# A change to a kernel

A Trainium2 kernel in Tile for eight cores. Each change is traced through the code before it is run; then its result is given, and at the end why.

## The inputs

From the reference program:

~~~python
D_MODEL = 2048
BATCH = 1
SEQ = 256
DEPTH = 2
CHUNK = 64
N_EVEN = (DEPTH + 1) // 2
N_ODD = DEPTH // 2
A_HEADS = 8
A_DK = 128
A_DV = 128
A_CONV = 4
B_GROUPS = 8
B_DG = 128
B_BLOCK = 128
A_QK = A_HEADS * A_DK
A_V = A_HEADS * A_DV
B_W = B_GROUPS * B_DG
A_QKV = 2 * A_QK + A_V
IN_COLS = A_QKV + A_V + 2 * A_HEADS + 2 * B_W
MIX_W = A_V + B_W
C_WIDTH = 31
D_FF = 4 * D_MODEL
EPS = 1e-6
kernel_name = "hybrid_deltanet_gmlp_conformer_block"
_drawn_inputs = setup_float32
def setup_float32(seed: int = 0) -> dict:
    key = jax.random.key(0)
    ks = iter(jax.random.split(key, 40))
    def nrm(shape, scale):
        return jax.random.normal(next(ks), shape, jnp.float32) * scale
    def gain(shape):
        return 1.0 + nrm(shape, 0.05)
    dt = jnp.exp(jax.random.uniform(next(ks), (N_EVEN, A_HEADS), jnp.float32,
                                    np.log(1e-3), np.log(1e-1)))
    return {
        "x": nrm((BATCH, SEQ, D_MODEL), 1.0),
        "e_norm": gain((N_EVEN, D_MODEL)),
        "e_w_in": nrm((N_EVEN, D_MODEL, IN_COLS), D_MODEL ** -0.5),
        "e_conv_w": nrm((N_EVEN, A_CONV, A_QKV), A_CONV ** -0.5),
        "e_a_log": jnp.log(jax.random.uniform(next(ks), (N_EVEN, A_HEADS), jnp.float32, 1.0, 16.0)),
        "e_dt_bias": dt + jnp.log(-jnp.expm1(-dt)),
        "e_o_norm": gain((N_EVEN, A_DV)),
        "e_ln_g": gain((N_EVEN, B_W)),
        "e_ln_b": nrm((N_EVEN, B_W), 0.02),
        "e_w_s": nrm((N_EVEN, B_GROUPS, B_BLOCK, B_BLOCK), B_BLOCK ** -0.5),
        "e_b_s": gain((N_EVEN, B_GROUPS, B_BLOCK)),
        "e_w_out": nrm((N_EVEN, MIX_W, D_MODEL), MIX_W ** -0.5),
        "o_norm": gain((N_ODD, D_MODEL)),
        "o_pw1": nrm((N_ODD, D_MODEL, 2 * D_MODEL), D_MODEL ** -0.5),
        "o_pw1_b": nrm((N_ODD, 2 * D_MODEL), 0.02),
        "o_dw": nrm((N_ODD, C_WIDTH, D_MODEL), C_WIDTH ** -0.5),
        "o_dw_b": nrm((N_ODD, D_MODEL), 0.02),
        "o_ln_g": gain((N_ODD, D_MODEL)),
        "o_ln_b": nrm((N_ODD, D_MODEL), 0.02),
        "o_pw2": nrm((N_ODD, D_MODEL, D_MODEL), D_MODEL ** -0.5),
        "o_pw2_b": nrm((N_ODD, D_MODEL), 0.02),
        "f_norm": gain((DEPTH, D_MODEL)),
        "f_w1": nrm((DEPTH, D_MODEL, D_FF), D_MODEL ** -0.5),
        "f_w2": nrm((DEPTH, D_FF, D_MODEL), D_FF ** -0.5),
        "final_norm": gain((D_MODEL,)),
    }
def setup_float32(seed=0):
    import zlib
    import numpy as np
    out = dict(_drawn_inputs(seed))
    spreads = {}
    factors = {'e_ln_g': 3.197,
     'e_ln_b': 8.0,
     'e_b_s': 2.762,
     'o_norm': 3.056,
     'o_pw1_b': 6.868,
     'o_dw_b': 4.007,
     'o_ln_g': 2.755,
     'o_ln_b': 8.0,
     'o_pw2_b': 5.099,
     'e_o_norm': 4.338}
    for name, (base, spread) in spreads.items():
        noise = np.random.default_rng([zlib.crc32(name.encode()), seed]).standard_normal(out[name].shape)
        drawn = base * np.exp(spread * noise) if base else spread * noise
        out[name] = __import__('jax').numpy.asarray(drawn.astype(out[name].dtype))
    for name, factor in factors.items():
        out[name] = (out[name] * factor).astype(out[name].dtype)
    return out
def setup_inputs():
    return {k: jnp.asarray(v).astype(jnp.bfloat16) for k, v in setup_float32(0).items()}
~~~

## The kernel

This version passes the check below. Parts that the changes do not touch are left out, as marked.

~~~python
from concourse import mybir, bass
import concourse.tile as tile
ALL = [list(range(8))]
ALU = mybir.AluOpType
AF = mybir.ActivationFunctionType
BF = mybir.dt.bfloat16
F32 = mybir.dt.float32
D = 2048
EPS = 1e-6
NEG = -30000.0
RSQRT2 = 0.7071067811865476
def input_shard_spec():
    c = ("core_a", "core_b", "hbm")
    return {
# ... lines 15 to 22 left out
        "o_dw_b": (None, c),
        "o_ln_g": (None, c),
        "o_ln_b": (None, c),
        "o_pw2_b": (None, c),
        "o_norm": (None, c),
        "f_norm": (None, c),
        "o_dw": (None, None, c),
        "e_a_log": (None, c),
        "e_dt_bias": (None, c),
        "final_norm": (c,),
    }
def kernel(tc, ins, outs):
    with tc.sbuf_pool(name="const", bufs=1) as cp, \
# ... lines 36 to 39 left out
        Kern(tc, ins, outs, cp, wp, ap, pp).run()
class Kern:
    def __init__(self, tc, ins, outs, cp, wp, ap, pp):
        self.tc, self.nc, self.ins, self.outs = tc, tc.nc, ins, outs
        self.cp, self.wp, self.ap, self.pp = cp, wp, ap, pp
        pass
    def big(self, name, dt=F32, n=512):
        return self.pp.tile([128, n], dt, name=name, tag="mm", bufs=4)
    def small(self, name, shape, dt=F32):
        return self.pp.tile(shape, dt, name=name, tag="sm", bufs=3)
    def t(self, shape, dt, name, bufs=2):
        return self.tp.tile(shape, dt, name=name, tag=name, bufs=bufs)
    def mm(self, out, lhsT, rhs, start=True, stop=True):
        self.lastmm = self.nc.tensor.matmul(out, lhsT=lhsT, rhs=rhs, start=start, stop=stop)
    def epoch(self, key, bufs):
        if self.cm is not None:
            self.cm.__exit__(None, None, None)
            self.cm = None
        if key is not None:
# ... lines 59 to 61 left out
    def bcast(self, dst, src, pat="R p f -> S p R f", a2a=False):
        r = self.free.pop(0)
        kw = {"rearrange": pat} if a2a else {"repeat": pat}
        n = self.cc.remote_dma_broadcast_einops(dst, src, remote_sem=r, **kw)
        self.cc.wait_inc(r, n, acquire=[dst])
    def warm(self, n, cols=512):
        for _ in range(n):
            self.mm(self.wps[:, 0:cols], self.idb[:], self.onesb[:, 0:1].broadcast_to([128, cols]))
    def powm(self, dst, src):
        n = src.shape[-1]
        self.nc.gpsimd.tensor_tensor(dst, src, self.mhalf[:, 0:n], ALU.pow)
    def run(self):
        nc, ap = self.nc, self.ap
        self.pidv = nc.vector.partition_id()
        self.cm = None
        self.S = [{} for _ in range(2)]
        self.consts()
        self.loads()
        for h, d in enumerate(self.S):
            d["mixall"] = ap.tile([128, 8, 256], BF, name=f"mixall{h}", tag=f"xA{h}")
            d["x1"] = ap.tile([128, 8, 256], BF, name=f"x1{h}", tag=f"xB{h}")
            d["st1"] = ap.tile([8, 128], F32, name=f"st1{h}", tag=f"st{h}")
        self.epoch(1, [d[k][:] for k in ("mixall", "x1", "st1") for d in self.S])
        with self.tc.sbuf_pool(name="tmpe", bufs=2) as self.tp:
            self.xprep()
            self.inproj()
            self.even()
        with self.tc.sbuf_pool(name="tmpl", bufs=2, reuse_waits="tile") as self.tp:
            self.dwd = self.tp.tile([128, 62, 128], BF, name="dwd", bufs=1)
            self.dwn = 0
            self.late()
    def epoch2(self):
        ap = self.ap
        bufs = []
        for h, d in enumerate(self.S):
            d["recv"] = ap.tile([128, 8, 256], BF, name=f"rcv0{h}", tag=f"rcv{h}")
            d["xc"] = ap.tile([128, 8, 258], BF, name=f"xc{h}", tag=f"xC{h}")
            d["stc"] = ap.tile([8, 128], F32, name=f"stc{h}")
            d["lnst"] = ap.tile([8, 256], F32, name=f"lnst{h}")
            d["z"] = ap.tile([128, 8, 256], BF, name=f"z{h}", tag=f"xA{h}")
            d["x3"] = ap.tile([128, 8, 256], BF, name=f"x3{h}", tag=f"xB{h}")
            d["st3"] = ap.tile([8, 128], F32, name=f"st3{h}", tag=f"st{h}")
            bufs += [d[k][:] for k in ("recv", "xc", "stc", "lnst", "z", "x3", "st3")]
        self.epoch(2, bufs)
    def epoch3(self):
        ap = self.ap
        bufs = []
        for h, d in enumerate(self.S):
            d["recv"] = ap.tile([128, 8, 256], BF, name=f"rcv1{h}", tag=f"rcv{h}")
            d["fall"] = ap.tile([128, 8, 258], BF, name=f"fall{h}", tag=f"xC{h}")
            bufs += [d[k][:] for k in ("recv", "fall")]
        self.epoch(3, bufs)
    def late(self):
        A, B = 0, 1
        self.out_mm(A, 0, {8: [lambda: self.pull(1)]})
        self.out_mm(A, 1)
        self.out_post(A)
        self.spread_x(A, "x1", "f_norm", 0)
        self.out_mm(B, 0)
        self.out_mm(B, 1, {8: [lambda: self.pull(1)]})
        self.spread_st(A, "st1")
# ... lines 123 to 129 stand in the diff
        self.cols_mlp(A, "st1")
        self.dgrow_mlp(A)
        self.mlp_w1(0, B, 1)
        self.rows_mlp(A)
        self.epoch2()
        for q in range(4):
            self.mlp_w2(0, A, q)
            if q == 0:
                self.cols_mlp(B, "st1")
                self.dgrow_mlp(B)
            if q == 1:
                self.rows_mlp(B)
        self.a2a(A)
        for q in range(4):
            self.mlp_w2(0, B, q)
            if q == 0:
                self.pull(2)
            if q == 1:
                self.sum0_mm(A)
                self.sum0_post(A)
                self.spread_x(A, "xc", "o_norm", 0)
            if q == 2:
                self.spread_st(A, "stc")
                self.pull(1)
        self.a2a(B)
        self.pw1m(A, (2, 3))
        self.cols_c(A)
        self.pull(2)
        self.pw1m(A, (0,))
        self.glu_rb(A)
        self.pw1m(A, (1,))
        self.glu_g(A)
        self.sum0_mm(B)
        self.glu_a(A)
        self.sum0_post(B)
        self.spread_x(B, "xc", "o_norm", 0)
        self.warm(1)
        self.dwconv(A, 0)
        self.spread_st(B, "stc")
        self.dwconv(A, 1, {12: [lambda: self.pull(1)]})
        self.pw1m(B, (2,))
        self.ln_stats(A)
        self.pw1m(B, (3,), {6: [lambda: self.pull(3)]})
# ... lines 173 to 193 stand in the diff
        self.ln_b(B)
        self.mlp_w1(1, A, 0, {1: [lambda: self.pull(2)], 2: [
            lambda: self.pw2_mm(B, 0), lambda: self.pw2_mm(B, 1), lambda: self.pw2_post(B), lambda: self.spread_x(B, "x3", "f_norm", 2)]})
        self.mlp_w1(1, A, 1, {1: [lambda: self.spread_st(B, "st3"), lambda: self.pull(5)]})
        self.epoch3()
        self.tok(A)
        self.tok(B)
        self.mlp_w1(1, B, 0)
        self.cols_mlp(A, "st3")
        self.cols_mlp(B, "st3")
        self.mlp_w1(1, B, 1)
        for q in range(4):
            self.mlp_w2(1, A, q)
        self.a2a(A)
        for q in range(4):
            self.mlp_w2(1, B, q)
        self.a2a(B)
        self.sum1(A)
        self.warm(7)
        self.sum1(B)
        self.finish(A)
        self.finish(B)
        self.epoch(None, None)
    def consts(self):
        nc, cp = self.nc, self.cp
        g = nc.gpsimd
        def sel(out, op, fill, base, pat, cm, in_=None):
            g.affine_select(out=out, in_=in_ if in_ is not None else out, pattern=pat, compare_op=op,
                            fill=fill, base=base, channel_multiplier=cm)
        self.mhalf = cp.tile([128, 4], F32, name="mhalf")
        g.memset(self.mhalf[:], -0.5)
        self.idb = cp.tile([128, 128], BF, name="idb")
# ... lines 226 to 245 left out
        def bd(n, nm):
            m = cp.tile([128, 128], BF, name=nm)
# ... lines 248 to 255 left out
        sel(self.bdd[:, 1], ALU.is_ge, 0.0, -1, [[1, 128]], -1, in_=self.bd8[:])
        self.bd64 = bd(64, "bd64")
        self.invd = cp.tile([8, 2], F32, name="invd")
        g.memset(self.invd[:, 0:1], 1.0 / D)
        g.memset(self.invd[:, 1:2], -1.0 / D)
        self.wps = self.pp.tile([128, 512], F32, name="wps", bufs=1)
    def masks(self):
        nc, cp = self.nc, self.cp
        self.bdo = cp.tile([128, 2, 128], BF, name="bdo")
        nc.vector.tensor_tensor(self.bdo[:, 0], self.bd64[:], self.bd8[:], ALU.subtract)
        nc.vector.tensor_scalar(self.bdo[:, 1], self.bd64[:], -1.0, -1.0, ALU.mult, ALU.add)
    def dma(self, out, in_, behind=None):
        i = self.nc.sync.dma_start(out=out, in_=in_)
        if behind is not None:
            self.dep(i, behind)
        return i
    def dep(self, i, j):
        self.tc.add_manual_dep(i.ins, j.ins.name, mybir.DependencyInfo(
            mybir.DependencyClass.Sync, mybir.DependencyReason.DATA), reason="pace")
    def gate(self):
        self.behind = self.lastmm
    def paced(self, out, in_):
        i = self.dma(out, in_, self.flight[-2] if len(self.flight) > 1 else None)
        if self.behind is not None:
            self.dep(i, self.behind)
            self.behind = None
        self.flight.append(i)
        return i
    def loads(self):
        nc, ins, cp, wp, ap = self.nc, self.ins, self.cp, self.wp, self.ap
        pid = self.pids = nc.sync.partition_id()
        self.flight = []
# ... lines 288 to 297 stand in the diff
        self.dma(P[16:112, :], ins["e_conv_w"][0].rearrange("k (r p) -> (k r) p", p=128))
        self.dma(P[112:113, :], ins["e_o_norm"][:, :])
        self.dma(self.xs[1], x[0, 128:256, :])
        wba = self.wba = wp.tile([128, 16, 16], BF, name="wba")
        self.dma(wba[:], win[0, :, 4096:4112].rearrange("(k p) c -> p k c", p=128))
        adt = self.adt = cp.tile([128, 2], BF, name="adt")
        self.dma(adt[:, 0:1], ins["e_a_log"][0:1, 0:1].broadcast_to([128, 1]))
        self.dma(adt[:, 1:2], ins["e_dt_bias"][0:1, 0:1].broadcast_to([128, 1]))
        winA = wp.tile([128, 4, 16, 128], BF, name="winA", tag="winA")
        winB = wp.tile([128, 2, 16, 128], BF, name="winB", tag="winB")
        slots = [winA[:, i] for i in range(4)] + [winB[:, i] for i in range(2)]
        def blk(base):
            w = slots.pop(0)
            self.dma(w, win[0, :, bass.ds(pid * 128 + base, 128)].rearrange("(k p) c -> p k c", p=128))
            return w
        self.wk = blk(1024)
        self.wq = blk(0)
        self.wv = blk(2048)
        self.ws = cp.tile([128, 128], BF, name="ws")
        self.dma(self.ws[:], ins["e_w_s"][0, 0])
        self.bs = cp.tile([1, 128], BF, name="bs")
        self.dma(self.bs[:], ins["e_b_s"][0])
        self.lg = cp.tile([128, 128], BF, name="lg")
        self.dma(self.lg[:], ins["e_ln_g"][:, :].broadcast_to([128, 128]))
        self.lb = cp.tile([128, 128], BF, name="lb")
        self.dma(self.lb[:], ins["e_ln_b"][:, :].broadcast_to([128, 128]))
        self.wvr = blk(5136)
        self.xo = ap.tile([128, 2, 256], BF, name="xo")
# ... lines 326 to 340 stand in the diff
            self.paced(w[:], ins["e_w_out"][0].rearrange("(k p) c -> p k c", p=128)[:, i * 8:i * 8 + 8])
            wout.append(w)
# ... lines 343 to 362 stand in the diff
        for _ in range(n):
            next(self.later)
    def chunks(self):
        yield from self.load_w1(0)
        yield from self.load_w2(0)
        yield from self.load_pw1()
        yield from self.load_pw2()
        yield from self.load_w1(1)
        yield from self.load_w2(1)
    def load_pw1(self):
        pw1 = self.wp.tile([128, 16, 512], BF, name="pw1", tag="winA")
        self.pw1 = lambda k, m: pw1[:, k, m * 128:(m + 1) * 128]
        pv = self.ins["o_pw1"][0].rearrange("(k p) c -> p k c", p=128)
        for j in (1, 0):
            for i in range(2):
                self.paced(pw1[:, i * 8:i * 8 + 8, j * 256:(j + 1) * 256],
                           pv[:, i * 8:i * 8 + 8, bass.ds(self.pids * 256 + 2048 * j, 256)])
                yield
    def load_pw2(self):
        pw2 = self.wp.tile([128, 16, 256], BF, name="pw2", tag="winB")
        self.pw2 = lambda k, m: pw2[:, k, m * 128:(m + 1) * 128]
        v = self.ins["o_pw2"][0].rearrange("(k p) c -> p k c", p=128)
        for i in range(2):
            self.paced(pw2[:, i * 8:i * 8 + 8], v[:, i * 8:i * 8 + 8])
            yield
    def load_w1(self, l):
        v = self.ins["f_w1"][l].rearrange("(k p) c -> p k c", p=128)
        ch = self.w1[l] = [None] * 4
        for c in range(4):
            w = ch[c] = self.wp.tile([128, 16, 256], BF, name=f"w1_{l}{c}", tag=f"w1_{c}")
            for i in range(2):
                self.paced(w[:, i * 8:i * 8 + 8], v[:, i * 8:i * 8 + 8, c * 256:(c + 1) * 256])
                yield
    def load_w2(self, l):
        v = self.ins["f_w2"][l].rearrange("(k p) c -> p k c", p=128)
        ch = self.w2[l] = [None] * 8
# ... lines 399 to 402 left out
    def pc(self, name, i=0):
        r = self.pidx[name] + i
        return self.pcol[:, r:r + 1]
    def xprep(self):
        nc, ap = self.nc, self.ap
        V = nc.vector
# ... lines 409 to 413 left out
        jk = [ap.tile([128, 8, 258], BF, name=f"junk{h}", tag=f"xC{h}")[:].rearrange("p a b -> p (a b)")[:, 0:D] for h in range(2)]
        pidv = self.pidv
        self.warm(3)
        sss = []
        for h in range(2):
            ss = self.t([128, 1], F32, "ss")
            nc.scalar.activation(jk[h], self.xs[h], AF.Square, accum_out=ss[:])
            sss.append(ss)
# ... lines 422 to 425 left out
        for h in range(2):
            for q in range(2):
                ps = self.big(f"xtp{h}{q}", BF, 1024)
# ... lines 429 to 431 left out
                if q == 1:
                    s1 = self.t([128, 1], F32, "ss1")
                    V.tensor_scalar(s1[:], sss[h][:], 1.0 / D, EPS, ALU.mult, ALU.add)
                    self.powm(rcol[:, h:h + 1], s1[:])
                nv = 5 if (h, q) == (1, 1) else 8
                dst = self.xT[:, q * 8:q * 8 + 8, h * 128:(h + 1) * 128]
                for j in range(nv, 8):
                    nc.scalar.activation(dst[:, j], ps[:, j * 128:(j + 1) * 128], AF.Copy, scale=self.pcol[:, q * 8 + j:q * 8 + j + 1])
                V.tensor_tensor(
                    dst[:, 0:nv], ps[:, 0:nv * 128].rearrange("p (a b) -> p a b", b=128),
                    self.pcol[:, q * 8:q * 8 + nv].unsqueeze(2).broadcast_to([128, nv, 128]), ALU.mult)
                if (h, q) == (0, 1):
                    V.tensor_copy(wsel[:, :, 0:1], self.wba[:, :, bass.ds(pidv, 1)])
                    V.tensor_copy(wsel[:, :, 1:2], self.wba[:, :, bass.ds(pidv + 8, 1)])
                    V.tensor_copy(csel[:].unsqueeze(2), self.pcol[:, 16:112].rearrange("p (a g) -> p a g", g=8)[:, :, bass.ds(pidv, 1)])
# ... lines 447 to 453 left out
    def inproj(self):
        nc, ap, cp = self.nc, self.ap, self.cp
        V = nc.vector
# ... lines 457 to 462 left out
        ba = self.small("ba", [128, 4])
        for h in range(2):
            if h == 1:
                self.warm(5, 256)
            for k in range(16):
                self.mm(ba[:, 2 * h:2 * h + 2], xT[:, k, h * 128:(h + 1) * 128], wsel[:, k, :], k == 0, k == 15)
        ps = self.big("ip1")
# ... lines 470 to 475 left out
        V.tensor_tensor(bas[:], ba[:].rearrange("p (h c) -> p h c", c=2), rcol[:].unsqueeze(2).broadcast_to([128, 2, 2]), ALU.mult)
# ... lines 477 to 479 left out
        V.tensor_scalar(y[:], bas[:, :, 1], dt32[:, 1:2], None, ALU.add)
# ... lines 481 to 487 left out
        nc.scalar.copy(R[:], rp[:])
        nc.scalar.preload_act_table_set("exp_and_others")
        sp = cp.tile([128, 2], F32, name="sp")
        V.scalar_tensor_tensor(sp[:], y[:], 0.0, ay[:], ALU.max, ALU.add)
# ... lines 492 to 500 left out
        self.warm(1, 256)
        ps = self.conv("cvk", 1)
# ... lines 503 to 517 left out
        ss = self.t([128, 2], F32, "qss")
        jk = self.t([128, 2, 128], F32, "jk")
        nc.scalar.activation(jk[:, 0], kk[:, 0], AF.Square, accum_out=ss[:, 0:1])
        V.scalar_tensor_tensor(jk[:, 1], kk[:, 1], 1.0, kk[:, 1], ALU.mult, ALU.mult, accum_out=ss[:, 1:2])
        V.tensor_scalar(ss[:], ss[:], 4 * EPS, None, ALU.add)
        rs = self.t([128, 2], F32, "qrs")
        self.powm(rs[:], ss[:])
# ... lines 525 to 529 left out
        V.tensor_scalar(beta[:], tb[:], 1.0, 0.5, ALU.add, ALU.mult)
        hbeta = self.hbeta = cp.tile([128, 2], F32, name="hbeta")
        V.tensor_scalar(hbeta[:], tb[:], 1.0, 0.25, ALU.add, ALU.mult)
# ... lines 533 to 542 left out
        for h in range(2):
            E = self.E[h]
            decl = cp.tile([128, 2, 128], BF, name=f"decl{h}")
            nc.gpsimd.tensor_tensor(decl[:], E[:, 0].unsqueeze(1).broadcast_to([128, 2, 128]), self.bdo[:], ALU.mult)
            self.decl.append(decl)
        qps = self.big("ip0")
        self.projmm(qps, self.wq)
        ds = [{"h": h} for h in range(2)]
        for d in ds:
            h = d["h"]
            kd = d["k"] = self.t([128, 2, 128], BF, "kd")
            V.tensor_scalar(kd[:, 0], kk[:, h], rs[:, h:h + 1], None, ALU.mult)
            V.tensor_scalar(kd[:, 1], kk[:, h], rs[:, h:h + 1], beta[:, h:h + 1], ALU.mult, ALU.mult)
# ... lines 556 to 558 left out
        for d in ds:
# ... lines 560 to 563 left out
            (V.tensor_copy if d["h"] else nc.scalar.copy)(T[:], tr[:].rearrange("p (a b) -> p a b", b=128))
        self.decmul(1)
        pv = self.pv = self.big("ip2")
        self.projmm(pv, self.wv, range(4))
        for d in ds:
            self.dp_kk(d)
        self.projmm(pv, self.wv, range(4, 8))
        self.ds = ds
# ... lines 572 to 575 left out
    def projmm(self, ps, w, ks=range(16)):
        for k in ks:
            self.mm(ps[:, 0:256], w[:, k, :], self.xT[:, k, :], k == 0, k == 15)
    def conv(self, name, c):
        ps = self.big(name)
# ... lines 581 to 585 left out
    def silu2(self, nm, ps):
# ... lines 587 to 589 left out
        self.nc.vector.scalar_tensor_tensor(o[:].rearrange("p a b -> p (a b)"), sg[:], 1.0, ps[:, 0:256], ALU.add, ALU.mult)
        return o
    def dp_kk(self, d):
        nc, h, T = self.nc, d["h"], d["T"]
        kh, kb = T[:, 0], T[:, 1]
        ps = self.big(f"kk{h}")
# ... lines 596 to 601 left out
    def dp_rest(self, d):
        V, ps, h = self.nc.vector, d["ps"], d["h"]
        LB = d["LB"] = self.pair("iLB")
        V.tensor_tensor(LB[:], ps[:, 0:128].unsqueeze(1).broadcast_to([128, 2, 128]), self.decl[h][:], ALU.mult)
    def gelu2(self, out, ps, nm):
        nc = self.nc
        e = self.t([128, ps.shape[-1]], F32, "erf" + nm, 1)
        nc.scalar.activation(e[:], ps, AF.Erf, scale=RSQRT2)
        nc.vector.scalar_tensor_tensor(out, e[:], 1.0, ps, ALU.add, ALU.mult)
    def pair(self, name, x=2):
        return self.t([128, x, 128], BF, name)
    def inv(self, d):
        nc, h = self.nc, d["h"]
        V = nc.vector
        I = self.idb[:]
        def ev(eng_v, out, in_):
            (V.tensor_copy if eng_v else nc.scalar.copy)(out, in_)
        def v2(ps, n=2):
            return ps[:, 0:n * 128].rearrange("p (a b) -> p a b", b=128)
        N = d["N"]
        ps = self.small("p1", [128, 512])
# ... lines 623 to 625 left out
        V.tensor_tensor(IN[:], N[:], self.idb[:].unsqueeze(1).broadcast_to([128, 2, 128]), ALU.add)
# ... lines 627 to 629 left out
        ps = self.small("p2", [128, 512])
# ... lines 631 to 639 left out
        L, B = d["LB"][:, 0], d["LB"][:, 1]
        yield
        ps = self.small("p3", [128, 512])
# ... lines 643 to 649 left out
        ps = self.small("p4", [128, 512])
# ... lines 651 to 655 left out
        V.tensor_tensor(IMT[:], M[:, 1], I, ALU.add)
        yield
        ps = self.small("p5", [128, 512])
# ... lines 659 to 663 left out
        ps = self.small("p6", [128, 512])
# ... lines 665 to 670 left out
        ps = self.small("p7", [128, 512])
# ... lines 672 to 676 left out
        ps = self.small("p8", [128, 512])
# ... lines 678 to 682 left out
        ps = self.small("p9", [128, 512])
# ... lines 684 to 687 left out
        ps = self.small("pa", [128, 512])
# ... lines 689 to 694 left out
    def o_fin(self, d, ps):
        nc = self.nc
        jk = self.t([128, 128], F32, "jk")
        ss = self.t([128, 1], F32, "oss")
        nc.scalar.activation(jk[:], ps, AF.Square, accum_out=ss[:])
        nc.vector.tensor_scalar(ss[:], ss[:], 1.0 / 128, EPS, ALU.mult, ALU.add)
        rs = d["ors"] = self.t([128, 1], F32, "ors")
        self.powm(rs[:], ss[:])
    def o_fin2(self, d, ps):
        on = d["on"] = self.t([128, 128], BF, "on")
# ... lines 705 to 708 left out
        nc.tensor.transpose(tr[:], d["on"][:], self.idb[:])
        nc.vector.tensor_tensor(self.mix[h][:, 0], tr[:], self.zg[:, h * 128:(h + 1) * 128], ALU.mult)
        self.bcast(self.S[h]["mixall"][:], self.mix[h][:].rearrange("p a b -> p (a b)"))
    def gmlp(self):
        nc, ap, cp = self.nc, self.ap, self.cp
        xT, R, rcol = self.xT, self.R, self.rcol
        V = nc.vector
        ds = self.ds
        S = nc.scalar
        cq = self.conv("cvq", 0)
# ... lines 719 to 723 left out
        V.scalar_tensor_tensor(q2[:].rearrange("p a b -> p (a b)"), sg[:], 1.0, cq[:, 0:256], ALU.add, ALU.mult)
        yield
        self.projmm(self.pv, self.wv, range(12, 16))
        ss = self.t([128, 2], F32, "qss")
        jk = self.t([128, 2, 128], F32, "jk")
        for h in range(2):
            S.activation(jk[:, h], q2[:, h], AF.Square, accum_out=ss[:, h:h + 1])
        V.tensor_tensor(self.pre[:, 2, 3:259], self.pv[:, 0:256], R[:], ALU.mult)
        V.tensor_scalar(ss[:], ss[:], 4 * EPS, None, ALU.add)
        rs = self.t([128, 2], F32, "qrs")
        self.powm(rs[:], ss[:])
        yield
        cv = self.conv("cvv", 2)
# ... lines 737 to 739 left out
        for h in range(2):
            V.tensor_scalar(qn[:, h], q2[:, h], rs[:, h:h + 1], 128.0 ** -0.5, ALU.mult, ALU.mult)
        yield
        vps = self.big("vr")
# ... lines 744 to 751 left out
        S.copy(qT[:], tr[:].rearrange("p (a b) -> p a b", b=128))
        for h in range(2):
            sl = sv[:, h * 128:(h + 1) * 128]
            V.tensor_scalar(sl, sl, 1.0, self.hbeta[:, h:h + 1], ALU.add, ALU.mult)
        yield
        vr(1, range(16))
        ap_ = self.small("attn", [128, 256])
        for h in range(2):
            self.mm(ap_[:, h * 128:(h + 1) * 128], ds[h]["T"][:, 0], qT[:, h])
# ... lines 761 to 763 left out
        for h in range(2):
            ds[h]["vb"] = vb[:, h]
            S.activation(vt[:, h], vps[:, h * 128:(h + 1) * 128], AF.Copy, scale=rcol[:, h:h + 1])
        yield
        ups = self.big("ups")
# ... lines 769 to 771 left out
        for h in range(2):
            at = ds[h]["at"] = self.t([128, 128], BF, "attnT")
            V.tensor_tensor(at[:], ap_[:, h * 128:(h + 1) * 128], self.E[h][:, 1], ALU.mult)
# ... lines 775 to 777 left out
        V.scalar_tensor_tensor(vg[:], ev[:], 1.0, vt[:], ALU.add, ALU.mult)
        kt = self.t([128, 128], BF, "kt")
        S.activation(kt[:], ds[0]["k"][:, 0], AF.Copy, scale=self.eG[:, 2:3])
# ... lines 781 to 783 left out
        V.tensor_scalar(kbe[:], ds[1]["k"][:, 1], self.eG[:, 1:2], None, ALU.mult)
        ds[0]["ex"], ds[1]["ex"] = kt, kbe
# ... lines 786 to 791 left out
        S.copy(qw[:], tr[:].rearrange("p (a b) -> p a b", b=128))
        nc.gpsimd.memset(qw[64:128, 1, 0:64], 0.0)
        ds[1]["qdT"], self.wsT = qw[:, 0], qw[:, 1]
        mv = self.t([128, 2, 2], F32, "bnmv")
        for h in range(2):
            st = self.t([128, 6], F32, "bnst")
            V.bn_stats(st[:], vg[:, h])
            V.bn_aggr(mv[:, h], st[:])
        ve = self.t([128, 2], F32, "bnve")
        V.tensor_scalar(ve[:], mv[:, :, 1], 4 * EPS, None, ALU.add)
# ... lines 802 to 810 left out
        for h in range(2):
            po = self.big(f"xot{h}", BF, 1024)
# ... lines 813 to 817 left out
        for h in range(2):
            xr = ap.tile([128, 2, 128], F32, name=f"xr{h}")
            S.copy(xr[:], pos[h][:, 0:256].rearrange("p (a b) -> p a b", b=128))
# ... lines 821 to 824 left out
    def xhat(self):
        vg, mv, vrs = self.bn
        self.xh = self.t([128, 2, 128], BF, "xhat", 1)
        for h in range(2):
            self.nc.vector.tensor_scalar(self.xh[:, h], vg[:, h], mv[:, h, 0:1], vrs[:, h:h + 1], ALU.subtract, ALU.mult)
    def xh_fin(self, i):
        a = (self.lg, self.lb)[i][:].unsqueeze(1).broadcast_to([128, 2, 128])
        self.nc.vector.tensor_tensor(self.xh[:], self.xh[:], a, (ALU.mult, ALU.add)[i])
# ... lines 833 to 837 left out
    def zgate(self, i):
        nc, ap, V = self.nc, self.ap, self.nc.vector
        if i == 0:
            self.zps = self.big("zps")
# ... lines 842 to 848 left out
    def zgate2(self):
            self.zg = self.ap.tile([128, 256], F32, name="zg")
            self.nc.vector.scalar_tensor_tensor(self.zg[:], self.zt[:], self.pc("e_o_norm"), self.sz[:], ALU.mult, ALU.mult)
    def even(self):
        nc, ap, cp = self.nc, self.ap, self.cp
        xT = self.xT
        V = nc.vector
        self.mix = [ap.tile([128, 2, 128], BF, name=f"mix{h}") for h in range(2)]
        ds = self.ds
        gens = [self.inv(d) for d in ds]
        sec = self.gmlp()
        for i in range(12):
            for g_ in gens:
                next(g_, None)
            next(sec, None)
        for _ in sec:
            pass
        a, b = ds
        ps = self.small("uA", [128, 128])
# ... lines 868 to 875 left out
        self.xhat()
        sp = self.small("S1", [128, 128])
        self.mm(sp[:], a["ex"][:], uA[:])
        S1 = self.t([128, 128], BF, "S1s")
        V.tensor_copy(S1[:], sp[:])
        oA = self.big("oA")
        self.mm(oA[:, 0:128], a["at"][:], uA[:])
        self.o_fin(a, oA[:, 0:128])
        self.zgate(3)
        self.xh_fin(0)
        vp = self.big("vn")
        self.mm(vp[:, 0:128], b["TT"][:], b["vb"], True, False)
        self.mm(vp[:, 0:128], wT[:], S1[:], False, True)
        vn = self.t([128, 128], BF, "vns")
        V.tensor_copy(vn[:], vp[:, 0:128])
        self.o_fin2(a, oA[:, 0:128])
        self.xh_fin(1)
        self.zgate2()
        ug = self.ug = ap.tile([128, 256], F32, name="ug")
        V.scalar_tensor_tensor(ug[:], self.eu[:], 1.0, self.ut[:], ALU.add, ALU.mult)
        oB = self.big("oB")
        self.mm(oB[:, 0:128], b["qdT"], S1[:], True, False)
        self.mm(oB[:, 0:128], b["at"][:], vn[:], False, True)
        self.mixb(0)
        self.o_fin3(a)
        self.o_fin(b, oB[:, 0:128])
        self.mixb(1)
        self.warm(2)
        pT = self.small("pT2", [128, 128], BF)
        nc.tensor.transpose(pT[:], self.P2[:], self.idb[:])
        V.tensor_copy(self.pcol[:, 128:256], pT[:])
# ... lines 907 to 913 stand in the diff
        src = self.t([128, 2, 128], BF, "xgsrc")
        for m in range(2):
            nc.vector.tensor_scalar(src[:, m], xn[:, m], self.pc(gname, goff + m), None, ALU.mult)
        d["xa"] = d[key][:, :, 0:256]
        if key == "xc":
            d["xa"] = d[key][:].rearrange("p a b -> p (a b)")[:, 0:D].rearrange("p (a b) -> p a b", b=256)
        self.bcast(d["xa"], src[:].rearrange("p a b -> p (a b)"))
        sq = d["sq"] = self.t([128, 2, 128], BF, "b512", 4)
        nc.scalar.activation(sq[:], xn[:], AF.Square)
    def spread_st(self, h, key):
        sq = self.S[h]["sq"]
        self.gstats(self.S[h][key], [[sq[:, 0], sq[:, 1]]])
    def gstats(self, dst, groups):
        nc = self.nc
        w = len(groups) * 128
        ps = self.small("st", [1, w])
        for i, gr in enumerate(groups):
            for m, a in enumerate(gr):
                self.mm(ps[:, i * 128:(i + 1) * 128], self.onesb[:, 0:1], a, m == 0, m == len(gr) - 1)
        s = self.t([1, w], F32, f"stsrc{w}")
        nc.vector.tensor_copy(s[:], ps[:])
        self.bcast(dst[:], s[:], "R p f -> S (R p) f")
    def stat_cols(self, dst, n):
        ps = self.small("sc", [128, n])
        for i in range(n):
            self.mm(ps[:, i:i + 1], dst[:, i * 128:(i + 1) * 128], self.onesf[0:8, 0:1])
        return ps
    def rowdiag(self, cols):
        n = cols.shape[-1]
        dg = self.t([128, n, 128], F32, f"dg{n}")
        for i in range(n):
# ... lines 945 to 948 left out
        ps = self.small("rb", [128, n * 128])
        self.mm(ps[:], self.onesf[:], dg[:].rearrange("p a b -> p (a b)"))
        return ps
    def out_mm(self, h, m, hooks={}):
        d = self.S[h]
        if m == 0:
            d["ops"] = self.big(f"op{h}")
        for k in range(16):
# ... lines 957 to 959 left out
            for f in hooks.get(k, ()):
                f()
    def out_post(self, h):
        xr, ps = self.xr[h], self.S[h]["ops"]
        self.nc.vector.tensor_tensor(xr[:], xr[:], ps[:, 0:256].rearrange("p (a b) -> p a b", b=128), ALU.add)
    def dwbuild(self, n):
        for i in range(self.dwn, min(62, self.dwn + n)):
            self.nc.vector.tensor_scalar(self.dwd[:, i], self.idb[:], self.pc("dw", i), None, ALU.mult)
        self.dwn = min(62, self.dwn + n)
    def mlp_w1(self, l, h, q, hooks={}):
        nc, d, w1 = self.nc, self.S[h], self.w1[l]
        if q == 0:
            d["hT"] = self.ap.tile([128, 8, 128], BF, name=f"hT{l}{h}", tag=f"hT{h}")
        xa, hT = d["xa"], d["hT"]
        ps = self.big(f"w1p{l}{h}{q}")
        for j in range(4):
            m = q * 4 + j
            for k in range(16):
                self.mm(ps[:, j * 128:(j + 1) * 128], w1[m // 2][:, k, (m % 2) * 128:(m % 2) * 128 + 128],
                        xa[:, k // 2, (k % 2) * 128:(k % 2) * 128 + 128], k == 0, k == 15)
            for f in hooks.get(j, ()):
                f()
        r = self.t([128, 512], BF, "relu")
        nc.scalar.activation(r[:], ps[:], AF.Relu)
        nc.vector.scalar_tensor_tensor(hT[:, q * 4:q * 4 + 4].rearrange("p a b -> p (a b)"), ps[:], 0.0, r[:], ALU.max, ALU.mult)
        if l == 0:
            self.dwbuild(4)
    def cols_mlp(self, h, key):
        V, d = self.nc.vector, self.S[h]
        sc = self.stat_cols(d[key], 1)
        c = self.t([128, 1], F32, "scol1", 4)
        V.tensor_scalar(c[:], sc[:], 1.0 / D, EPS, ALU.mult, ALU.add)
        rc = d["r2"] = self.t([128, 1], F32, "r2c", 2)
        V.reciprocal(rc[:], c[:])
    def dgrow_mlp(self, h):
        self.S[h]["dg"] = self.rowdiag(self.S[h]["r2"])
    def rows_mlp(self, h):
        d = self.S[h]
        rp = self.rowb(d["dg"])
        rb = d["r2"] = self.t([128, 128], F32, "rb")
        self.nc.scalar.copy(rb[:], rp[:])
    def mlp_w2(self, l, h, q):
        nc, d, w2 = self.nc, self.S[h], self.w2[l]
        hT = d["hT"]
# ... lines 1004 to 1025 stand in the diff
    def a2a(self, h):
        d = self.S[h]
        self.bcast(d["recv"][:], d["send"][:], "R p S f -> S p R f", a2a=True)
    def sum0_mm(self, h):
        d = self.S[h]
        ps = d["sps"] = self.big(f"sum{h}")
        for R in range(8):
            self.mm(ps[:, 0:256], self.idb[:], d["recv"][:, R, :], R == 0, R == 7)
    def sum0_post(self, h):
        V, d = self.nc.vector, self.S[h]
        t = self.t([128, 2, 128], F32, "w1k", 4)
        V.tensor_tensor(t[:], d["sps"][:, 0:256].rearrange("p (a b) -> p a b", b=128),
                        d["r2"][:].unsqueeze(1).broadcast_to([128, 2, 128]), ALU.mult)
        V.tensor_tensor(self.xr[h][:], self.xr[h][:], t[:], ALU.add)
    def pw1m(self, h, ms, hooks={}):
        d = self.S[h]
        xa = d["xa"]
        for m in ms:
            key = f"pw{m // 2}"
            if key not in d:
                d[key] = self.big(f"pw1{h}{m // 2}")
            for k in range(16):
                self.mm(d[key][:, (m % 2) * 128:(m % 2) * 128 + 128], self.pw1(k, m),
                        xa[:, k // 2, (k % 2) * 128:(k % 2) * 128 + 128], k == 0, k == 15)
                for f in hooks.get(k, ()):
                    f()
    def cols_c(self, h):
        V, d = self.nc.vector, self.S[h]
        sc = self.stat_cols(d["stc"], 1)
        c = self.t([128, 1], F32, "scol1", 4)
        V.tensor_scalar(c[:], sc[:], 1.0 / D, EPS, ALU.mult, ALU.add)
        rc = d["rc"] = self.t([128, 1], F32, "rcc")
        self.powm(rc[:], c[:])
    def glu_rb(self, h):
# ... lines 1060 to 1062 left out
        self.nc.scalar.copy(rb[:], rp[:])
    def glu_s(self, h, g):
# ... lines 1065 to 1067 left out
        self.nc.vector.tensor_tensor(d["glu"][:, 2 * g:2 * g + 2], d[f"pw{g}"][:, 0:256].rearrange("p (a b) -> p a b", b=128),
                                     d["rrb"][:].unsqueeze(1).broadcast_to([128, 2, 128]), ALU.mult)
    def glu_g(self, h):
        nc, d = self.nc, self.S[h]
        self.glu_s(h, 1)
        sg = d["sgm"] = self.t([128, 2, 128], F32, "w1k", 4)
        for m in range(2):
            nc.scalar.activation(sg[:, m], d["glu"][:, 2 + m], AF.Sigmoid, bias=self.pc("bg", m))
        if h == 1:
            nc.scalar.preload_act_table_set("silu_and_others")
    def glu_a(self, h):
        nc, d, V = self.nc, self.S[h], self.nc.vector
        if h == 0:
            self.zp = self.ap.tile([128, 2, 288], BF, name="zpad")
            V.memset(self.zp[:, :, 0:30], 0.0)
        self.glu_s(h, 0)
        for m in range(2):
            V.scalar_tensor_tensor(self.zp[:, m, 30 + h * 128:30 + h * 128 + 128], d["glu"][:, m], self.pc("ba", m),
                                   d["sgm"][:, m], ALU.add, ALU.mult)
    def dwconv(self, h, m, hooks={}):
        nc, d = self.nc, self.S[h]
        if m == 0:
            d["y"] = self.ap.tile([128, 2, 128], F32, name=f"y{h}")
            d["yb"] = self.t([128, 2, 128], BF, "b512", 4)
            d["ysq"] = self.t([128, 2, 128], BF, "b512", 4)
        ps, zp, y = self.big(f"dw{h}{m}"), self.zp, d["y"]
        for k in range(31):
            self.mm(ps[:, 0:128], self.dwd[:, k * 2 + m], zp[:, m, h * 128 + k:h * 128 + k + 128], k == 0, k == 30)
            for f in hooks.get(k, ()):
                f()
        db = self.pc("o_dw_b", m)
        sl = ps[:, 0:128]
        nc.scalar.activation(d["ysq"][:, m], sl, AF.Square, bias=db)
        nc.vector.tensor_scalar(d["yb"][:, m], sl, db, None, ALU.add)
        nc.vector.tensor_scalar(y[:, m], sl, db, None, ALU.add)
    def ln_stats(self, h):
# ... lines 1104 to 1124 stand in the diff
        V, y = nc.vector, d["y"]
        rp = self.rowb(d["dg"])
        t = self.t([128, 2, 128], F32, "w1k", 4)
        V.tensor_tensor(t[:], y[:], rp[:, 0:128].unsqueeze(1).broadcast_to([128, 2, 128]), ALU.mult)
        V.tensor_tensor(t[:], t[:], rp[:, 128:256].unsqueeze(1).broadcast_to([128, 2, 128]), ALU.add)
        zz = self.t([128, 2, 128], BF, "b512", 4)
# ... lines 1131 to 1143 stand in the diff
            V.scalar_tensor_tensor(xr[:, m], ps[:, m * 128:(m + 1) * 128], self.pc("o_pw2_b", m), xr[:, m], ALU.add, ALU.add)
    def tok(self, h):
        nc = self.nc
        ps = self.small(f"xtk{h}", [128, 256])
        for m in range(2):
            nc.tensor.transpose(ps[:, m * 128:(m + 1) * 128], self.xr[h][:, m], self.idf[:])
        xt = self.S[h]["xtok"] = self.ap.tile([128, 256], F32, name=f"xtok{h}")
        nc.scalar.copy(xt[:], ps[:])
    def sum1(self, h):
        nc, ap, d = self.nc, self.ap, self.S[h]
        V = nc.vector
        ps = self.big(f"fs{h}")
        for R in range(8):
            self.mm(ps[:, 0:256], self.idb[:], d["recv"][:, R, :], R == 0, R == 7)
        x4 = self.t([128, 2, 128], F32, "w1k", 4)[:].rearrange("p a b -> p (a b)")
# ... lines 1159 to 1178 stand in the diff
~~~

## The check

Each version is built for the chip and then run in the instruction-level simulator with its race detector on. The run must end, and the outputs must be finite and agree with the reference within bounds. A version can fail by a data race, a semaphore race, a deadlock, NaN or inf, wrong values, a read of memory that it has not written, or a refusal by the build. The simulator fills memory that was never written with NaN and refuses most reads of bytes that still belong to an earlier tile. Tile gives a tile its slot at its first write; tiles of one tag take their slots in the order in which the code first writes them, while other ready work may be reordered; a deadlock over slots is found when the kernel is built.

## Change 1, to the kernel above

~~~diff
--- before.py
+++ after.py
@@ -123,7 +123,7 @@
         self.out_post(B)
         self.spread_x(B, "x1", "f_norm", 0)
         self.spread_st(B, "st1")
-        self.warm(3)
+        self.warm(5)
         self.mlp_w1(0, A, 0, {0: [lambda: self.pull(12)]})
         self.mlp_w1(0, A, 1)
         self.mlp_w1(0, B, 0)
@@ -173,21 +173,22 @@
         self.cols_c(B)
         self.pw1m(B, (0,))
         self.glu_rb(B)
-        self.ln_a(A)
+        self.ln_a1(A)
         self.pw1m(B, (1,))
         self.glu_g(B)
+        self.ln_a2(A)
         self.glu_a(B)
         self.ln_b(A)
         self.warm(2)
         self.dwconv(B, 0)
         self.dwconv(B, 1, {8: [lambda: self.pull(1)]})
-        self.pw2_mm(A, 0)
-        self.ln_stats(B)
+        self.pw2_mm(A, 0, {5: [lambda: self.ln_stats(B)]})
         self.pw2_mm(A, 1)
         self.pw2_post(A)
         self.spread_x(A, "x3", "f_norm", 2)
         self.warm(3)
-        self.ln_a(B)
+        self.ln_a1(B)
+        self.ln_a2(B)
         self.spread_st(A, "st3")
         self.pull(1)
         self.warm(4)
@@ -288,10 +289,22 @@
         self.behind = None
         x = ins["x"]
         win = ins["e_w_in"]
+        P2 = self.P2 = cp.tile([128, 128], BF, name="prow2")
+        nc.gpsimd.memset(P2[64:128], 0.0)
+        self.pidx = {"e_norm": 0, "conv": 16, "e_o_norm": 112, "ba": 128, "bg": 130}
+        r128 = lambda v: v.rearrange("(r p) -> r p", p=128)
+        row = 4
+        for nm, a, n in [(nm, r128(ins[nm][0]), 2) for nm in ("o_norm", "o_dw_b", "o_ln_g", "o_ln_b", "o_pw2_b")] + [
+                ("f_norm", ins["f_norm"][:, :].rearrange("l (r p) -> (l r) p", p=128), 4),
+                ("dw", ins["o_dw"][0].rearrange("k (m p) -> (k m) p", p=128), 62)]:
+            nc.scalar.dma_start(out=P2[row:row + n, :], in_=a)
+            self.pidx[nm] = 128 + row
+            row += n
+        self.fn = cp.tile([128, 256], BF, name="fn")
+        nc.scalar.dma_start(out=self.fn[:], in_=ins["final_norm"][:].rearrange("(a c) -> a c", a=1).broadcast_to([128, 256]))
         nc.scalar.preload_act_table_set("natural_log_exp_and_others")
         P = self.P = cp.tile([128, 128], BF, name="prow")
         nc.gpsimd.memset(P[96:128], 0.0)
-        r128 = lambda v: v.rearrange("(r p) -> r p", p=128)
         self.xs = [ap.tile([128, 8, 256], BF, name=f"xs{h}", tag=f"rcv{h}")[:].rearrange("p a b -> p (a b)") for h in range(2)]
         self.dma(self.xs[0], x[0, 0:128, :])
         self.dma(P[0:16, :], r128(ins["e_norm"][0]))
@@ -326,15 +339,9 @@
         self.dma(self.xo[:], x[0, :, bass.ds(pid * 256, 256)].rearrange("(h p) c -> p h c", p=128))
         self.wu = blk(4112)
         self.wz = blk(3072)
-        P2 = self.P2 = cp.tile([128, 128], BF, name="prow2")
-        nc.gpsimd.memset(P2[64:128], 0.0)
-        self.pidx = {"e_norm": 0, "conv": 16, "e_o_norm": 112}
-        row = 128
-        def prm(name, ap_, n):
-            nonlocal row
-            self.dma(P2[row - 128:row - 128 + n, :], ap_)
-            self.pidx[name] = row
-            row += n
+        b1 = ins["o_pw1_b"][0]
+        self.dma(P2[0:2, :], r128(b1[bass.ds(pid * 256, 256)]))
+        self.dma(P2[2:4, :], r128(b1[bass.ds(pid * 256 + 2048, 256)]))
         wout = []
         for i in range(2):
             w = wp.tile([128, 8, 256], BF, name=f"wout{i}", tag=f"w2_{6 + i}")
@@ -343,20 +350,7 @@
         self.wout = lambda k, m: wout[k // 8][:, k % 8, m * 128:(m + 1) * 128]
         self.w1, self.w2 = [None, None], [None, None]
         self.later = self.chunks()
-        for _ in range(4):
-            next(self.later)
-        prm("f_norm", ins["f_norm"][:, :].rearrange("l (r p) -> (l r) p", p=128), 4)
-        prm("o_norm", r128(ins["o_norm"][0]), 2)
-        for nm in ("o_dw_b", "o_ln_g", "o_ln_b", "o_pw2_b"):
-            prm(nm, r128(ins[nm][0]), 2)
-        b1 = ins["o_pw1_b"][0]
-        prm("ba", r128(b1[bass.ds(pid * 256, 256)]), 2)
-        prm("bg", r128(b1[bass.ds(pid * 256 + 2048, 256)]), 2)
-        prm("dw", ins["o_dw"][0].rearrange("k (m p) -> (k m) p", p=128), 62)
-        assert row <= 256, row
-        self.fn = cp.tile([128, 256], BF, name="fn")
-        self.dma(self.fn[:], ins["final_norm"][:].rearrange("(a c) -> a c", a=1).broadcast_to([128, 256]))
-        for _ in range(2):
+        for _ in range(6):
             next(self.later)
     def pull(self, n):
         self.gate()
@@ -907,7 +901,7 @@
         self.warm(2)
         self.o_fin2(b, oB[:, 0:128])
         self.o_fin3(b)
-        self.warm(6)
+        self.warm(8)
     def spread_x(self, h, key, gname, goff):
         nc, d = self.nc, self.S[h]
         xn = self.xr[h]
@@ -1004,22 +998,22 @@
         if q == 0:
             d["send"] = self.ap.tile([128, 8, 256], BF, name=f"snd{l}{h}", tag=f"snd{h}")
         ps = self.big(f"w2p{l}{h}{q}")
-        if l == 0:
-            for j in range(4):
-                m = q * 4 + j
+        ps2 = self.big(f"w2q{l}{h}") if q == 3 else None
+        at = lambda a: ps[:, a:a + 256] if ps2 is None or a < 256 else ps2[:, a - 256:a]
+        o = d["send"][:, 2 * q:2 * q + 2].rearrange("p a b -> p (a b)")
+        for j in range(2):
+            if l == 0:
+                for i in range(2):
+                    for k in range(8):
+                        self.mm(at(256 * j)[:, i * 128:(i + 1) * 128], w2[2 * q + j][:, k, i * 128:(i + 1) * 128], hT[:, k], k == 0, k == 7)
+            else:
                 for k in range(8):
-                    self.mm(ps[:, j * 128:(j + 1) * 128], w2[m // 2][:, k, (m % 2) * 128:(m % 2) * 128 + 128], hT[:, k], k == 0, k == 7)
-        else:
-            for j in range(2):
-                for k in range(8):
-                    self.mm(ps[:, j * 256:(j + 1) * 256], hT[:, k], w2[q * 2 + j][:, k, :], k == 0, k == 7)
-        o = d["send"][:, 2 * q:2 * q + 2].rearrange("p a b -> p (a b)")
-        if q == 3:
-            nc.scalar.copy(o[:, 0:256], ps[:, 0:256])
-            nc.vector.tensor_copy(o[:, 256:512], ps[:, 256:512])
-        elif q % 2 == 0:
+                    self.mm(at(256 * j), hT[:, k], w2[q * 2 + j][:, k, :], k == 0, k == 7)
+            if ps2 is not None:
+                (nc.scalar.copy if j else nc.vector.tensor_copy)(o[:, 256 * j:256 * j + 256], at(256 * j))
+        if q in (0, 2):
             nc.vector.tensor_copy(o, ps[:])
-        else:
+        elif q == 1:
             nc.scalar.copy(o, ps[:])
         if l == 0:
             self.dwbuild(6)
@@ -1104,21 +1098,23 @@
         d = self.S[h]
         yb, sq = d["yb"], d["ysq"]
         self.gstats(d["lnst"], [[yb[:, 0], yb[:, 1]], [sq[:, 0], sq[:, 1]]])
-    def ln_a(self, h):
+    def ln_a1(self, h):
         V, d = self.nc.vector, self.S[h]
         st = d["lnst"]
         sc = self.small("sc", [128, 3])
-        self.mm(sc[:, 0:1], st[:, 0:128], self.invd[:, 0:1])
-        self.mm(sc[:, 1:2], st[:, 0:128], self.invd[:, 1:2])
+        self.mm(sc[:, 0:2], st[:, 0:128], self.invd[:, 0:2])
         self.mm(sc[:, 2:3], st[:, 128:256], self.invd[:, 0:1])
-        c = self.t([128, 3], F32, "scol3")
+        c = d["lnc"] = self.t([128, 3], F32, "scol3")
         V.tensor_copy(c[:], sc[:])
         ve = self.t([128, 1], F32, "lnv")
         V.scalar_tensor_tensor(ve[:], c[:, 0:1], c[:, 1:2], c[:, 2:3], ALU.mult, ALU.add)
         V.tensor_scalar(ve[:], ve[:], 0.0, EPS, ALU.max, ALU.add)
-        rm = self.t([128, 2], F32, "lnr")
+        rm = d["lnr"] = self.t([128, 2], F32, "lnr")
         self.powm(rm[:, 0:1], ve[:])
-        V.tensor_tensor(rm[:, 1:2], c[:, 1:2], rm[:, 0:1], ALU.mult)
+    def ln_a2(self, h):
+        d = self.S[h]
+        rm = d["lnr"]
+        self.nc.vector.tensor_tensor(rm[:, 1:2], d["lnc"][:, 1:2], rm[:, 0:1], ALU.mult)
         d["dg"] = self.rowdiag(rm)
     def ln_b(self, h):
         nc, ap, d = self.nc, self.ap, self.S[h]
@@ -1131,13 +1127,15 @@
         for m in range(2):
             nc.scalar.activation(zz[:, m], t[:, m], AF.Silu, bias=self.pc("o_ln_b", m), scale=self.pc("o_ln_g", m))
         self.bcast(d["z"][:], zz[:].rearrange("p a b -> p (a b)"))
-    def pw2_mm(self, h, m):
+    def pw2_mm(self, h, m, hooks={}):
         d = self.S[h]
         if m == 0:
             d["pps"] = self.big(f"pw2{h}")
         for k in range(16):
             self.mm(d["pps"][:, m * 128:(m + 1) * 128], self.pw2(k, m),
                     d["z"][:, k // 2, (k % 2) * 128:(k % 2) * 128 + 128], k == 0, k == 15)
+            for f in hooks.get(k, ()):
+                f()
     def pw2_post(self, h):
         V, xr, ps = self.nc.vector, self.xr[h], self.S[h]["pps"]
         for m in range(2):
@@ -1159,20 +1157,20 @@
         V.scalar_tensor_tensor(x4, ps[:, 0:256], d["r2"][:], d["xtok"][:], ALU.mult, ALU.add)
         src = self.t([128, 258], BF, "fsrc")
         jk = self.t([128, 2, 128], F32, "w1k", 4)[:].rearrange("p a b -> p (a b)")
-        s4 = self.t([128, 1], F32, "s4")
-        nc.scalar.activation(jk, x4, AF.Square, accum_out=s4[:])
+        nc.scalar.activation(jk, x4, AF.Square, accum_out=src[:, 256:258].bitcast(F32))
         V.tensor_tensor(src[:, 0:256], x4, self.fn[:], ALU.mult)
-        V.tensor_copy(src[:, 256:257], s4[:])
-        V.tensor_tensor(src[:, 257:258], s4[:], src[:, 256:257], ALU.subtract)
         self.bcast(d["fall"][:], src[:])
     def finish(self, h):
         nc, d = self.nc, self.S[h]
         V, dst = nc.vector, d["fall"]
         ss = self.t([128, 1], F32, "fss")
-        V.tensor_reduce(ss[:], dst[:, :, 256:258], mybir.AxisListType.XY, ALU.add)
+        V.tensor_reduce(ss[:], dst[:, :, 256:258].bitcast(F32), mybir.AxisListType.XY, ALU.add)
         V.tensor_scalar(ss[:], ss[:], 1.0 / D, EPS, ALU.mult, ALU.add)
         rs = self.t([128, 1], F32, "frs")
         self.powm(rs[:], ss[:])
         o = self.ap.tile([128, 8, 256], BF, name=f"fo{h}", tag=f"snd{h}")
-        V.tensor_scalar(o[:], dst[:, :, 0:256], rs[:], None, ALU.mult)
-        nc.sync.dma_start(out=self.outs[0][0, h * 128:(h + 1) * 128, :], in_=o[:].rearrange("p a b -> p (a b)"))
+        for i in range(2):
+            sl = slice(4 * i, 4 * i + 4)
+            V.tensor_scalar(o[:, sl], dst[:, sl, 0:256], rs[:], None, ALU.mult)
+            nc.sync.dma_start(out=self.outs[0][0, h * 128:(h + 1) * 128, 1024 * i:1024 * i + 1024],
+                              in_=o[:, sl].rearrange("p a b -> p (a b)"))
~~~

### Trace

1. Hunks in order.
 - `late`: `warm(3)` becomes `warm(5)`, writing `wps`.
 - `late`: `ln_a` is split, with `ln_a2(A)` placed after `glu_g(B)`; `ln_stats(B)` becomes a hook at k=5 of `pw2_mm(A, 0)`. Tags `sm`, `scol3`, `lnr`, `dg2`.
 - `loads`: `P2`, its row map and `fn` move up, and their DMAs go to the ACT queue; `ba` and `bg` take rows 0 to 3 on the sync queue; six `next` calls are merged.
 - `even`: `warm(6)` becomes `warm(8)`.
 - `mlp_w2`: q=3 uses a second PSUM tile `w2q`, tag `mm`.
 - `ln_a1`: two one-column matmuls become one of two columns.
 - `pw2_mm`: gains hooks.
 - `sum1`, `finish`: the fp32 sum travels as raw bits in two bf16 columns; the output is stored in halves.

2. `warm`: each matmul writes `self.wps[:, 0:cols]` with start=True, and `wps` has its own bank (`bufs=1`). The PSUM total is 4 `mm` + 3 `sm` + 1 = 8 banks. More trips only rewrite it. Closed.

3. Row map of `P2`: `row = 4` gives o_norm 4-5, o_dw_b 6-7, o_ln_g 8-9, o_ln_b 10-11, o_pw2_b 12-13, f_norm 14-17, dw 18-79. The sync DMAs fill 0-1 (`ba`) and 2-3 (`bg`). `pidx` holds 128, 130 and 128+row, so `pc("dw", 61)` is column 146+61=207, below 256. Rows 0-63 are all covered by DMA. Rows 64-127 are covered by `memset(P2[64:128], 0.0)`, and dw overwrites 64-79. Every name in the printed `pc` calls is present.

4. Does the dw DMA race with the memset? The memset is on GpSimd and the DMA on the ACT queue. They overlap in rows 64-79, both go through the same tile, and the memset comes first in code, so the write-after-write dependency is tracked and given a wait. The transpose `nc.tensor.transpose(pT[:], self.P2[:], self.idb[:])` reads the whole tile and waits for all nine DMAs across both queues. The Trainium skill's DMA page says DMAs on one queue are not ordered at completion, only by semaphore; a per-access wait is exactly that. The row sets of the DMAs are disjoint.

5. Python scope in `loads`: `r128` is now defined before the list of parameters and is used later for `P[0:16, :]` and `b1`. `prm` is gone and each of its calls lay in the removed lines. `b1` is defined before use. `fn` has shape [128, 256], and `final_norm` is sharded to 256 per core. It is first read in `sum1`. A plain DMA from the ACT queue is legal hardware DGE, without cast.

6. Pacing: previously 4+2 calls of `next`, now 6, all with `behind` None. `flight` therefore receives the same entries, and `load_w1(0)` yields 8, so two stay for the first two `pull` calls. Totals in `pull` are unchanged.

7. `ln_a1`: `self.mm(sc[:, 0:2], st[:, 0:128], self.invd[:, 0:2])` has lhsT [8,128] and rhs [8,2], so out is [128,2]: mean and minus mean. The third column follows with start=True. By the skill's PSUM page that clears only bits, not data, and columns 0-1 need no further add. `V.tensor_copy(c[:], sc[:])` reads all three written columns.

8. Does `lnr` or `scol3` lose its slot between the halves? Both have 2 buffers; A takes one, and B takes the other in `ln_a1(B)`, after `ln_a2(A)`. `rm[:, 0:1]` is written by GpSimd and `rm[:, 1:2]` by VectorE before `rowdiag(rm)`. Between the halves, `pw1m(B, (1,))` and `glu_g(B)` touch `mm`, `w1k` and `glu`. `d["dg"]` for A is set in `ln_a2(A)` and read in `ln_b(A)`, with only `glu_a(B)` between.

9. Hook at k=5: `pps` holds partial sums after k=0..5 in an `mm` bank. `gstats` writes tile `st` in an `sm` bank. Can its first matmul clear bits of `pps`? The zero region is one bank, and two live tiles have different banks; closed. Is there a wait cycle? PE waits for `yb`/`ysq` of B, which ACT and VectorE form from the `dwconv(B)` banks, already finished on PE before `pw2_mm`. Neither needs `pps`. The broadcast pops `free` in the same sequence, because no other broadcast sits between.

10. `mlp_w2`, q=0, l=0: j=0, i=1 writes columns 128-255 from `w2[0][:, k, 128:256]`; formerly m=1 gave `w2[0]`, the same half. j=1, i=0 is column 256 from `w2[1]`, formerly m=2. Middle trip, q=1: `w2[2]`, `w2[3]`. q=3: j=0 goes to `ps[:, 0:256]`; j=1 gives `at(256)` = `ps2[:, 0:256]`. VectorE copies the first into `o[:, 0:256]`, ACT the second into `o[:, 256:512]`. Only written columns are read. `q in (0, 2)` and `q == 1` leave q=3 out, so `ps[:, 256:512]` stays unread.

11. Do four `mm` slots hold? At q=3 the live tiles are at most the preceding `w2p`, `ps` and `ps2`. `sum0_mm(A)` at q=1 is drained by `sum0_post(A)` before q=3. `ps` is first written before `ps2`, as created. Copying `ps` while PE fills `ps2` touches different banks. No cycle appears.

12. `sum1`: `src[:, 256:258].bitcast(F32)` starts at byte 512, a multiple of 4, and is one fp32 per partition, legal for an ACT accumulator output into SBUF. VectorE writes columns 0-255, disjoint bytes. The broadcast has `src` as source, so it must wait for both writers.

13. `finish`: `dst[:, :, 256:258].bitcast(F32)` has row pitch 258 bf16 = 129 fp32 and offset 128, with 8 x 1 elements per partition. Byte addresses are 516R+512, all multiples of 4. The reduction adds 8 values in fp32, the same sum as the former high-plus-low pair, more exactly.

14. Can the raw bits be taken for NaN? The low half of an fp32 viewed as bf16 has exponent 255 in about 1 of 256 cases, and there are 128*2*8 = 2048 values, so about 8 such patterns travel. No arithmetic instruction reads them as bf16: `V.tensor_scalar` reads `dst[:, sl, 0:256]`, and the reduction reads the fp32 view. The transfer is bf16 to bf16, hence a copy. It fails only if the simulator inspects a DMA's elements, which no printed line shows.

15. Output halves: i=0 covers `o[:, 0:4]` to columns 0-1023, i=1 covers `o[:, 4:8]` to 1024-2047. Each DMA reads what its own `tensor_scalar` wrote. The slot `snd{h}` is freed when the a2a has read it, which the tile wait covers.

16. No fault is found. The riskiest new access is the fp32 view inside `fall`; it is closed by the 129-element pitch and by `dst[:, :, 256:258].bitcast(F32)` as its only reader. The remaining doubt is a NaN test on the copied bf16 patterns. The forecast is a pass.

Verdict before the run: it passes the check (chance of passing: 77 in 100).

### Result

The version produced NaN or inf.

~~~text
concourse.bass_interp.WorkerFailure: Worker process crashed during simulation: 1 (exit code 1), 4 (exit code 1), 6 (exit code 1)
Worker 1 raised bass_rust.NonfiniteError: fsrc_2725 has 1 nan elements, 0.0030281007751937986%
(The other workers' errors are in this exception's `raised`, and on stderr.)
~~~

## Trying a fix

Step 14 names the fault. `fsrc_2725` is worker 1's bf16 `src`: one NaN among 128 x 258 = 33024 elements is 0.003028%, a low half of the sum's raw bits. The repair must send `src` under a dtype in which every element is finite; fp32 does.

~~~diff
--- before.py
+++ after.py
@@ -1160,5 +1160,5 @@
         nc.scalar.activation(jk, x4, AF.Square, accum_out=src[:, 256:258].bitcast(F32))
         V.tensor_tensor(src[:, 0:256], x4, self.fn[:], ALU.mult)
-        self.bcast(d["fall"][:], src[:])
+        self.bcast(d["fall"][:].bitcast(F32), src[:].bitcast(F32))
     def finish(self, h):
         nc, d = self.nc, self.S[h]
~~~

As fp32, words 0 to 127 take their exponent from an odd bf16 column, which is finite, and word 128 is the finite sum. The broadcast carries 129 words in the same 516 bytes, at 4-byte offsets, with unchanged counts and space. The risks are a finiteness test that follows the tile's own bf16 type, and a broadcast that rejects a viewed destination. `gstats` already broadcasts fp32, which favours a pass. Chance of passing: 80 in 100.

The patched version passed the check.

The pass confirms that the bf16 reading of the sum's bits in the broadcast was the fault. The program moves the same bytes as before, so the patch only quiets the check, and it gives up neither order nor any part of the change. The patched version was not run on a chip.

## Why change 1 failed

The finiteness test follows the dtype under which an instruction reads the bytes. The message names `src`, and the patch that passed alters only the broadcast, so this broadcast's source is tested, although nothing computes on it. The pass shows that the view decides: `src` and `fall` are still declared `BF`, and with both operands viewed as `F32` the broadcast is accepted.

Before the change `V.tensor_copy(src[:, 256:257], s4[:])` and the subtraction stored two genuine bf16 numbers.

The Trainium skill's DMA page speaks of a cast where source and destination dtypes differ or the destination is float32r; both were bf16, and `finish` reads the sum only as fp32. On a chip the copy would deliver the right bits, and only the checker objects.

The trace in hindsight. Step 14 reached the exact hazard and then dropped it. It counted 2048 values and "about 8 such patterns", then closed with "No arithmetic instruction reads them as bf16" and left the test of copied elements as "which no printed line shows". The forecast of a pass thus rested on a copy being exempt, which was not checked. The check's own wording lists "NaN or inf" among the ways to fail and does not limit that entry to the outputs. With about 8 bad patterns expected over eight cores, a test of the broadcast's source as bf16 was nearly certain to fire.

The addresses and the sum in step 13 are right, but it weighed only the reads in `finish`, not the bf16 view in `self.bcast(d["fall"][:], src[:])`. Step 16 then ranked the point as a remaining doubt under a pass. It named the reader of the fp32 view in `fall` and passed over the broadcast's read of `src`.

To carry over. Where a change stores fp32 bits in a tile declared bf16, ask which instruction, a broadcast included, reads them under the bf16 dtype, and count how many low halves have an all-ones exponent.
